# A change to a kernel

A Trainium2 kernel in raw Bass. Each change is traced through the code before it is run; then its result is given, and at the end why.

## The inputs

From the reference program:

~~~python
D_MODEL = 1024
BATCH = 1
SEQ = 512
DEPTH = 2
GRID_W = 64
EPS = 1e-6
Q_BLOCK = 128
ROPE_THETA = 10000.0
NEG_INF = -1e30
N_GROUPS = 4
GROUP_WIDTH = D_MODEL // N_GROUPS
MIX_WIDTH = N_GROUPS * GROUP_WIDTH
D_FF = 256 * ((8 * D_MODEL // 3 + 255) // 256)
NA_HEAD_DIM = 64
NA_HEADS = GROUP_WIDTH // NA_HEAD_DIM
NA_KH = 8
NA_KW = 16
MLA_HEADS = 4
MLA_V = GROUP_WIDTH // MLA_HEADS
MLA_NOPE = 64
MLA_ROPE = 32
MLA_Q_RANK = D_MODEL // 4
MLA_KV_RANK = D_MODEL // 8
DIFF_HEADS = 4
DIFF_V = GROUP_WIDTH // DIFF_HEADS
DIFF_QK = DIFF_V // 2
GQA_HEADS = 4
GQA_KV_HEADS = 2
GQA_DIM = GROUP_WIDTH // GQA_HEADS
T5_BUCKETS = 32
T5_MAX_DIST = 128
A_IN = 3 * NA_HEADS * NA_HEAD_DIM
B_IN = MLA_Q_RANK + MLA_KV_RANK + MLA_ROPE
C_IN = 3 * DIFF_HEADS * DIFF_V
D_IN = (GQA_HEADS + 2 * GQA_KV_HEADS) * GQA_DIM
IN_WIDTH = A_IN + B_IN + C_IN + D_IN
IN_SPLITS = [A_IN, A_IN + B_IN, A_IN + B_IN + C_IN]
DEPTH_2 = 1
D_MIX = D_MODEL
D_GROUP = D_MIX // 4
HEAD_DIM = 64
def setup_inputs(seed=0):
    out = dict(first_inputs(seed))
    for name, value in second_inputs(seed + 1).items():
        if name != "x":
            out[name + "_2"] = value
    return out
def setup_inputs(seed=0):
    import zlib
    import numpy as np
    out = dict(_drawn_inputs(seed))
    spreads = {}
    factors = {'na_q_norm': 2.801,
     'na_k_norm': 3.006,
     'mla_q_lat_norm': 3.06,
     'mla_q_norm': 3.273,
     'mla_k_norm': 2.911,
     'diff_q_norm': 3.804,
     'diff_k_norm': 3.815,
     'gqa_q_norm': 3.039,
     'b_forget_2': 46.28,
     'rwkv_w2_2': 8.0,
     'rwkv_a0_2': 4.501,
     'rwkv_a2_2': 4.441,
     'rwkv_ln_g_2': 5.867,
     'rwkv_ln_b_2': 8.0,
     'lru_conv_b_2': 4.053,
     'lru_b_a_2': 64.0,
     'lru_b_x_2': 50.524}
    for name, (base, spread) in spreads.items():
        noise = np.random.default_rng([zlib.crc32(name.encode()), seed]).standard_normal(out[name].shape)
        drawn = base * np.exp(spread * noise) if base else spread * noise
        out[name] = jnp.asarray(drawn.astype(out[name].dtype))
    for name, factor in factors.items():
        out[name] = (out[name] * factor).astype(out[name].dtype)
    return out
~~~

## The kernel

This version passes the check below. Parts that the changes do not touch are left out, as marked.

~~~python
from contextlib import ExitStack
import numpy as np
import concourse.bass as bass
from concourse import mybir
F32 = mybir.dt.float32
F32R = mybir.dt.float32r
ALU = mybir.AluOpType
ACT = mybir.ActivationFunctionType
AX = mybir.AxisListType
P = 128
D = 1024
S = 512
DEPTH = 2
GRID_W = 64
EPS = 1e-6
NEG = -1e30
G = D // 4
F = 256 * ((8 * D // 3 + 255) // 256)
KD = D // P
KF = F // P
T = S // P
# ... lines 22 to 26 left out
Q_RANK, KV_RANK = D // 4, D // 8
# ... lines 28 to 53 left out
PAN_FFN2 = PAN_OUT + D // PW
# ... lines 55 to 81 left out
    rest, last = diff[2 * T:], list(mla)
# ... lines 83 to 167 left out
def in2_step(kind, at, t=1):
# ... lines 169 to 208 left out
OUT_NORM = norm_at(DEPTH, 0)
def build_program(nc, A, out):
    ctx = ExitStack()
    with ctx:
# ... lines 213 to 242 left out
        ones = sb("ones", [P, P])
# ... lines 244 to 248 left out
        mean_sq = sb("mean_sq", [P, T])
        ssq_tok = sb("ssq_tok", [P, T])
        rstd_tok = sb("rstd_tok", [P, T])
        mean_next = sb("mean_next", [P, T])
        rstd_x = sb("rstd_x", [P, T])
        rstd_y = sb("rstd_y", [P, T])
        seg_ms = sb("seg_ms", [P, T, N_SEG])
        seg_rs = sb("seg_rs", [P, T, N_SEG])
        lat_ms = sb("lat_ms", [P, T, 2 * HEADS])
        lat_rs = sb("lat_rs", [P, T, 2 * HEADS])
        gn_ms = sb("gn_ms", [P, T, HEADS])
        mix_ms = sb("mix_ms", [P, 2, T, HEADS])
        mix_rs = sb("mix_rs", [P, 2, T, HEADS])
        gn_rs = sb("gn_rs", [P, T, HEADS])
        gn_eps = sb("gn_eps", [P, 1])
        top = sb("top", [P, 2, 2])
        total = sb("total", [P, 8])
        share = sb("share", [P, 8])
        ratio = sb("ratio", [P, 1])
        lam = sb("lam", [P, 4])
        junk = sb("junk", [P, G])
        gain_rope = sb("gain_rope", [P, 2, T, 2 * ROPE])
        rope_ms = sb("rope_ms", [P, T])
        proj = wide[:, 0:T * IN_W].rearrange("p (t n) -> p t n", t=T)
        x_tok = wide[:, 0:T * D].rearrange("p (t n) -> p t n", t=T)
        qk_T = work[:, :].rearrange("p (j s) -> p j s", j=KF)
        MQ_T, LAT_T, NA_T = 16, 16, 18
        assert LAT_T * S >= 4 * PAN and NA_T + 4 == KF
        def df_tile(l):
            return 4 * (slot(l, PAN_IN + N_IN - 1) == 0)
        def gq_tile(l):
            return 4 - df_tile(l)
        def mk_tile(l):
            return 8 + 4 * (slot(l, PAN_OUT) == 0)
        lat_T = [qk_T[:, LAT_T, :], qk_T[:, LAT_T + 1, :], wide[:, T * IN_W:T * IN_W + S]]
        mix_rows = mixed[:, :, :, :].rearrange("p a t n -> p (a t n)").rearrange("p (j s) -> p j s", j=4)
        silu, hid_full = probs, probsT
        x_gain = mix_rows[:, 0:2, :]
        sq_sum, rstd = mix_rows[:, 2, :], mix_rows[:, 3, :]
        sq_row, diag = probs, probsT[:, 0, :]
        sq_next, sq_next_row = rstd, probsT
        rstd_in, diag_in = sq_sum, probsT[:, 1, :]
        x_gains = wide[:, 0:KD * S].rearrange("p (k s) -> p k s", k=KD)
        def lat_squares(t, j):
            w = HEADS * (NOPE if j else QKD)
            if t % 2:
                return spare[:, 2 + j, 0:w]
            a = T * IN_W + S + j * HEADS * QKD
            return wide[:, a:a + w]
        KEY_ROPE = T * IN_W + S + HEADS * (QKD + NOPE)
        assert KEY_ROPE + T * ROPE <= KF * S
        key_rope = wide[:, KEY_ROPE:KEY_ROPE + T * ROPE].rearrange("p (t n) -> p t n", t=T)
        def squares_row(g, t):
            return (probs if t < 2 else probsT)[:, t % 2, :]
        def group_of(v, g):
            return v[:, :, GROUPS[g][0][1]:GROUPS[g][-1][1] + GROUPS[g][-1][2]]
        banks = ctx.enter_context(nc.psum_tensor("bank", [P, 8 * S], F32))
        bank = [banks[:, b * S:(b + 1) * S] for b in range(8)]
        def two_banks(b):
            return banks[:, b * S:(b + 2) * S].rearrange("p (j s) -> p j s", j=2)
        SCORE, TURNED, MIXED, MISC = 0, 2, 4, 6
        PAIR_TURNED, PAIR_MIXED = 4, 6
        OUT_BANKS = (4, 5, 7, 2), (0, 1, 3, 4)
        def out2_bank(d):
            return bank[(d + 2) % 4]
        def col(name, j=0, n=1):
            a = COLS[name][0] + j
            return cols[:, a:a + n]
        def value_half(mixer, h):
            return {"na": h % 2, "diff": h // 2 % 2, "gqa": h // 2, "mla": 1}[mixer] * HD
        def pair_probs(p):
            if p % RING == 2:
                return late_hi if p < FIRST["diff"] else qk_T[:, KF - 2:KF]
            return spare_hi[:, 0:2] if p % RING else probs[:, :, :]
        def pair_probsT(p):
            return spare_lo[:, 0:2] if p % 2 else probsT[:, :, :]
        def mix_of(mixer):
            if mixer == "gqa":
                return spare_hi[:, 2:4].rearrange("p a s -> p (a s)").rearrange("p (t n) -> p t n", t=T)
            return mixed[:, mixer == "diff"]
        def mix_gain(mixer, j):
            return col("diff_subln") if mixer == "diff" else col(mixer + "_beta", j)
        def operand(l, c):
            return at_layer(l, 3 * KD, c * KD)
        OPERAND_2 = DEPTH * 3 * KD
        def row(name):
            a, n = ROWS[name]
            return rows[:, a:a + n]
        const_loaded = sem("const_loaded")
        x_loaded = [sem(f"x_loaded{c}") for c in range(2)]
        first_gate_loaded = [sem(f"first_gate_loaded{c}") for c in range(2)]
        first_gate_hi = sem("first_gate_hi")
        first_gate_split = sem("first_gate_split")
        gain_loaded = sem("gain_loaded")
        layer_loaded = sem("layer_loaded")
        raw_loaded = [sem(f"raw_loaded{s}") for s in range(2)]
        hi_ready = [sem(f"hi_ready{s}") for s in range(2)]
        split_ready = [sem(f"split_ready{s}") for s in range(2)]
        ones_ready = sem("ones_ready")
        bias_ready = sem("bias_ready")
        x_turned = sem("x_turned")
        x_copied_act = sem("x_copied_act")
        x_copied_dve = sem("x_copied_dve")
        x_ready = sem("x_ready")
        sq_ready = sem("sq_ready")
        ssq_ready = sem("ssq_ready")
        mean_ready = sem("mean_ready")
        rstd_ready = sem("rstd_ready")
        sq_added = sem("sq_added")
        sq_next_ready = sem("sq_next_ready")
        sq_next_added = sem("sq_next_added")
        mean_next_ready = sem("mean_next_ready")
        rstd_next_ready = sem("rstd_next_ready")
        diag_ready = sem("diag_ready")
        spread_done = sem("spread_done")
        gain_ready = sem("gain_ready")
        h_hi_ready = sem("h_hi_ready")
        h_ready = sem("h_ready")
        gate_scaled = sem("gate_scaled")
        pair_free = sem("pair_free")
        hid_whole = sem("hid_whole")
        hid_hi_ready = sem("hid_hi_ready")
        y_hi_ready = sem("y_hi_ready")
# ... lines 372 to 542 left out
        out2_added = sem("out2_added")
# ... lines 544 to 549 left out
        def parts(at, k, n, a=0):
# ... lines 551 to 571 left out
        def _(sp):
            x_cut = [slice(c * (D // 2), (c + 1) * (D // 2)) for c in range(2)]
# ... lines 574 to 588 left out
            def load_gate_up(l, f, i, tile, more=0, whole=True):
                take(l, i, more)
                for j, w in enumerate((w_gate[f], w_up[f])):
                    if j == 0 and not whole:
                        continue
                    sp.dma_start(raw[:, slot(l, i), j * D:(j + 1) * D].rearrange("p (k n) -> p k n", k=KD),
# ... lines 595 to 630 left out
            for l in range(DEPTH):
# ... lines 632 to 638 left out
                for c in range(D // PW):
# ... lines 640 to 657 left out
            for c in range(D // PW):
# ... lines 659 to 680 left out
        def _(pe):
# ... lines 682 to 687 left out
            def sums_of_squares(n, next_=None):
                pe.wait_ge(ones_ready, 1)
                pe.wait_ge(sq_added, (n + 1) * (KD - 1))
                for t in range(T):
                    last = pe.matmul(bank[MISC][:, t:t + 1], sq_sum[:, t * P:(t + 1) * P], ones[:, 0:1], start=True, stop=True)
                if next_ is not None:
                    pe.wait_ge(sq_next_added, (next_ + 1) * (KD - 1))
                    for t in range(T):
                        last = pe.matmul(bank[MISC][:, T + t:T + t + 1], sq_next[:, t * P:(t + 1) * P], ones[:, 0:1],
                                         start=True, stop=True)
                last.then_inc(ssq_ready, 1)
            def spread_roots(n, both):
                pe.wait_ge(diag_ready, n + 1)
                for b, d in ((MISC + 1, diag), (MISC, diag_in)) if both else ((MISC + 1, diag),):
                    for t in range(T):
                        cut = slice(t * P, (t + 1) * P)
                        last = pe.matmul(bank[b][:, cut], ones[:, :], d[:, cut], start=True, stop=True)
# ... lines 705 to 721 left out
            def gate_up(l, i, b, g, more=0, ready=None, between=None):
                split(l, i, more)
                pe.wait_ge(pair_free, g + 1)
                for j in range(2):
                    last = product(bank[2 * b + j][:, :], w_parts(slot(l, i), KD, P, slice(None), j * D), h_parts(), KD,
# ... lines 727 to 730 left out
            def first_gate_up():
# ... lines 732 to 749 left out
                product(bank[1][:, :], w_parts(0, KD, P, slice(None), D), h_parts(), KD).then_inc(gate_up_done, 1)
# ... lines 751 to 758 left out
            def ffn(l, f):
                c = 0 if f == 1 else 2
                for half in range(2):
                    first, g = ffn_first(f, half), hid_at(l, f, half)
                    if half == 0:
# ... lines 764 to 766 left out
                        else:
                            gate_up(l, first, 0, g, ready=operand(l, c), between=lambda: sums_of_squares(n, next_))
# ... lines 769 to 779 left out
            def project(l):
                for n in range(N_IN):
# ... lines 782 to 788 left out
                    for t in range(T):
# ... lines 790 to 799 left out
                        if m == 2:
                            sums_of_squares(norm_at(l, MIX_NORM))
            def turn(l, n):
# ... lines 803 to 810 left out
                b = bank[MISC + turn_bank(n)]
# ... lines 812 to 959 left out
            def project2():
                for m, (n, kind, at, t) in enumerate(IN2_STEPS):
# ... lines 962 to 978 left out
                    if m == 0:
                        sums_of_squares(norm_at(DEPTH - 1, NEXT_NORM), DEPTH - 1)
# ... lines 981 to 987 left out
            def lru_gate_products(ct):
# ... lines 989 to 992 left out
                for g, name in enumerate(("w_a", "w_x")):
                    for par in range(2):
                        rows_ = slice(par * HD, (par + 1) * HD)
                        last = pe.matmul(bank[MISC + g][rows_, :], small(name)[rows_, ct * HD:(ct + 1) * HD],
                                         lru_xc[rows_, ct, :], start=True, stop=True)
                last.then_inc(lru_gates, 1)
            def rwkv_rates(ct):
# ... lines 1000 to 1005 left out
                for g in range(2):
                    rows_ = slice(g * RW_LORA, (g + 1) * RW_LORA)
                    last = pe.matmul(bank[MISC + g][:, :], small("lora_w")[rows_, cut], rw_lora[rows_, :],
                                     start=True, stop=True)
                last.then_inc(lora_up, 1)
            def rwkv_key_sums():
                pe.wait_ge(kk_sq, 1)
                pe.wait_ge(rates_ready, 2)
                for ct in range(2):
                    last = pe.matmul(bank[MISC + ct][:, :], small("head_ones"), rw_norm[:, ct, :], start=True, stop=True)
# ... lines 1016 to 1025 left out
            def rwkv_bonus():
                pe.wait_ge(bonus_ready, 1)
                for t in range(T):
                    for ct in range(2):
                        last = pe.matmul(bank[MISC][:, t * HEADS:(t + 1) * HEADS], rw_bonus[:, ct, t * P:(t + 1) * P],
# ... lines 1031 to 1172 left out
            def rwkv_inverses():
# ... lines 1174 to 1181 left out
                for e in range(2):
                    halves(bank[MISC + e],
                           lambda r, z, par, ci, pair: pairs_a[e][r, par, (4 + 2 * ci + pair) * HD:(5 + 2 * ci + pair) * HD],
                           lambda r, z, par, ci, pair: vc_tok[r, 2 * e + ci, unit_cut(2 * pair + par)]).then_inc(fromv_done, 1)
                for v in range(1, LEVELS):
# ... lines 1187 to 1197 left out
                    if v in (1, 3):
# ... lines 1199 to 1202 left out
                        rwkv_pairs(v // 2, rw_rho, MISC)
# ... lines 1204 to 1259 left out
                    for par, pair, z, head in units if keep else []:
                        pe.matmul(bank[g % 2][par * HD:(par + 1) * HD, unit_cut(pair)], kappa_tok[rows_, c, head],
                                  vc_tok[rows_, c, head], start=(pair == 0), stop=False, skip_group_check=True)
                    if g < 2:
                        pe.wait_ge(pairs_taken, 2)
                        if g:
                            pe.wait_ge(wu_ready, 2)
                        rwkv_out_values(g)
                    if c:
                        if c > 2 and half == 0:
                            pe.wait_ge(y_ready, c - 2)
                            rwkv_out_values(c - 1)
                        rwkv_out(c - 1, 2 * half)
                    if g == 2:
                        pe.wait_ge(y_split, at_layer(DEPTH, 2 * len(MIXERS), 4))
                        pe.wait_ge(hi_ready[slot(DEPTH, PAN2_OUT)], used(DEPTH, PAN2_OUT) + 1)
                    if g >= 2:
                        out2_product(0, early[g - 2:g - 1], (0, 1), begin=(g == 2))
                    if keep:
                        pe.wait_ge(sa_ready, g + 1)
                        for par, pair, z, head in units:
                            last = pe.matmul(bank[g % 2][par * HD:(par + 1) * HD, unit_cut(pair)], beta_tok[rows_, c, head],
                                             sa_tok[rows_, e, unit_cut(z)], start=False, stop=True, skip_group_check=True)
                        last.then_inc(state_done, 1)
                    if c:
                        last = rwkv_out(c - 1, 2 * half + 1)
                        if half:
                            last.then_inc(y_done, 1)
                pe.wait_ge(y_ready, T - 2)
                rwkv_out_values(T - 1)
                pe.wait_ge(sa_ready, N_CHUNK)
                for h in range(HEADS):
                    last = rwkv_out(T - 1, h)
                last.then_inc(y_done, 1)
            project2()
            fox()
            stick()
            rwkv_inverses()
            rwkv_states()
            out2_product(1, early, (0, 1), begin=True)
            split(DEPTH, PAN2_OUT)
            out2_product(0, early, (2,))
            pe.wait_ge(gated, 1 + T)
            for j in range(2):
                turn_tokens(TURN2_OUT + j, [y_tok[:, i, j * P:(j + 1) * P] for i in range(T)], MISC + j)
            out2_product(1, early, (2,))
            split(DEPTH, PAN2_OUT + 1)
            pe.wait_ge(state_ready, N_CHUNK - 1)
            out2_product(2, early, (0, 1, 2), begin=True)
            pe.wait_ge(y_split, at_layer(DEPTH, 2 * len(MIXERS), 6))
            for d in range(KD):
                if d < 3:
                    last = out2_product(d, late, (0, 1, 2), end=True)
                else:
                    if d % 2 == 0:
                        split(DEPTH, PAN2_OUT + d // 2)
                    if d >= 4:
# ... lines 1317 to 1325 stand in the diff
                    if half and b in OUT_BANKS[0]:
                        pe.wait_ge(y_copied[0], OUT_BANKS[0].index(b) + 1)
# ... lines 1328 to 1336 stand in the diff
                at = slot(l, i)
                act.wait_ge(raw_loaded[at], (used(l, i, more) + 1) * 32)
                act.copy(w_hi[:, at, 0:n], raw[:, at, 0:n]).then_inc(hi_ready[at], 1)
            def square(n, k):
                if k >= 2:
                    act.wait_ge(sq_added, n * (KD - 1) + max(k - 2, 1))
                act.activation(sq_row[:, k % 2, :], xT[:, k, :], ACT.Square).then_inc(sq_ready, 1)
            def square_next(l, k):
                if k >= 2:
                    act.wait_ge(sq_next_added, l * (KD - 1) + max(k - 2, 1))
                act.activation(sq_next_row[:, k % 2, :], xT[:, k, :], ACT.Square, scale=col("final_norm", k))\
                    .then_inc(sq_next_ready, 1)
            def first_part(first, k, x):
                act.wait_ge(gain_ready, first + k + 1)
                act.copy(h_hi[:, k, :], x).then_inc(h_hi_ready, 1)
            def final_square(k):
                act.wait_ge(out2_added, k + 1)
                square(OUT_NORM, k)
            def inverse_root(to, x):
                act.activation(to, x, ACT.Ln)
# ... lines 1357 to 1363 stand in the diff
                    act.wait_ge(mean_next_ready, next_ + 1)
                    inverse_root(rstd_y[:, :], mean_next[:, :]).then_inc(rstd_next_ready, 1)
            def gate_up(l, g, b, at):
                act.wait_ge(gate_scaled, g + 1)
                act.activation(silu[:, b, :], silu[:, b, :], ACT.Silu).then_inc(silu_ready, 1)
            def hid_part(g, b, at):
                act.wait_ge(hid_whole, g + 1)
                act.copy(hid_hi_flat[:, at], hid_full[:, b, :]).then_inc(hid_hi_ready, 1)
            hid_hi_flat = hid_hi[:, :, :].rearrange("p k s -> p (k s)")
            def after_ffn(l, f, c):
                if f == 1:
                    split(l, PAN_IN + c, PAN)
                else:
                    split(l + 1, c, PAN)
            def ffn(l, f):
                for half in range(2):
                    first, g = ffn_first(f, half), hid_at(l, f, half)
                    if half == 0:
                        n, _, next_ = ffn_norm(l, f)
                        if n:
                            norm_root(n, next_)
                    def tile(j, i, next_):
                        at = bass.ds(i * (2 * S) + j * S, S) if i is not None else slice(j * S, (j + 1) * S)
                        turn_ = 0 if i is None else i * 2
                        more = 0 if i is None else i
                        gate_up(l, g + turn_ + j, j % 2, at)
                        split(l, first + j + 2, next_, more)
                        hid_part(g + turn_ + j, j % 2, at)
                    tile(0, None, PAN)
                    with act.Fori(0, (KH - 3) // 2) as i:
                        for j in (1, 2):
                            tile(j, i, PAN)
                    for j in (KH - 2, KH - 1):
                        tile(j, None, KH * P)
                    d = down_at(l, f, half)
                    if half == 0:
                        with act.Fori(0, KD // 2 - 1) as i:
                            for c in range(2):
                                act.wait_ge(down_done, d + i * 2 + c + 1)
                                split(l, first + KH + c + 2, KH * P, i)
                        for c in range(2):
                            act.wait_ge(down_done, d + KD - 2 + c + 1)
                            split(l, ffn_first(f, 1) + c, PAN)
                        continue
                    h = operand(l, 1) if f == 1 else operand(l + 1, 0)
                    n = norm_at(l, MIX_NORM if f == 1 else NEXT_NORM)
                    if f == 1:
                        act.wait_ge(layer_loaded, at_layer(l, 48, 48))
                    for k in range(KD):
                        act.wait_ge(down_done, d + k + 1)
                        if k + 2 < KD:
                            split(l, first + KH + k + 2, KH * P)
                        first_part(h, k, x_gain[:, k % 2, :])
                        square(n, k)
                        if f == 2:
                            square_next(l, k)
                        if k + 2 >= KD:
# ... lines 1421 to 1450 left out
            def out_splits(l, first, done, count, after, finish):
                for c in range(2, D // PW + (2 if after is None else 1)):
                    if c < D // PW or after is not None:
                        act.wait_ge(done, count + (c - 1) * (PW // P))
                        split(l, first + c if c < D // PW else after + c - D // PW, PAN)
# ... lines 1456 to 1480 left out
            def turn_copy(l, n):
                kind, t, _ = TURNS[n]
                act.wait_ge(turned, at_layer(l, N_TURNED, n + 1))
                whole = bank[MISC + turn_bank(n)]
# ... lines 1485 to 1555 left out
            def y_first_part(l, n):
                mixer, j = TURNS[n][0][2:], TURNS[n][1]
                act.wait_ge(turned, at_layer(l, N_TURNED, n + 1))
                act.activation(h_hi[:, 2 * MIX_AT[mixer] + j, :], bank[MISC + turn_bank(n)], ACT.Copy,
# ... lines 1560 to 1569 left out
            act.nop().then_inc(sq_ready, KD)
# ... lines 1571 to 1577 left out
            act.preload_act_table_set("natural_log_exp_and_others")
# ... lines 1579 to 1593 left out
            act.copy(w_hi[:, 0, D:PAN], raw[:, 0, D:PAN]).then_inc(hi_ready[0], 1)
            first_squares(1)
            first_squares(2).then_inc(ssq_ready, 1)
            first_copy(5)
            first_copy(6)
            act.wait_ge(mean_ready, 1)
            inverse_root(rstd_tok[:, :], mean_sq[:, :]).then_inc(rstd_ready, 1)
# ... lines 1601 to 1617 left out
            def project2():
                norm_root(norm_at(DEPTH - 1, NEXT_NORM), DEPTH - 1)
                act.wait_ge(diag_ready, spread_at(DEPTH - 1, NEXT_NORM) + 1)
                for m, (n, kind, at, t) in enumerate(IN2_STEPS):
# ... lines 1622 to 1635 left out
                    if m == LAST_GATE:
                        act.preload_act_table_set("natural_log_exp_and_others")
# ... lines 1638 to 1647 left out
            def lru_sigmoids(ct):
                act.wait_ge(lru_gates, ct + 1)
                act.activation(lru_r[:, ct, :], bank[MISC][:, :], ACT.Sigmoid, bias=col2("lru_b_a_2", ct))
                act.activation(lru_i[:, ct, :], bank[MISC + 1][:, :], ACT.Sigmoid, bias=col2("lru_b_x_2", ct))\
# ... lines 1652 to 1671 left out
            def rwkv_sigmoids(ct):
                act.wait_ge(lora_up, ct + 1)
                act.activation(rw_ld[:, ct, :], bank[MISC][:, :], ACT.Sigmoid, bias=col2("rwkv_w0_2", ct))
                act.activation(rw_a[:, ct, :], bank[MISC + 1][:, :], ACT.Sigmoid, bias=col2("rwkv_a0_2", ct))\
# ... lines 1676 to 1758 left out
            def out_first_parts():
                for j in range(2):
                    act.wait_ge(turn2, TURN2_OUT + j + 1)
                    act.copy(h_hi[:, 4 + j, :], bank[MISC + j][:, :]).then_inc(y_hi_ready, 1)
# ... lines 1763 to 1775 left out
            def rwkv():
                for e in range(2):
                    act.wait_ge(fromv_done, e + 1)
                    act.copy(from_v[:, e, :], bank[MISC + e][:, :]).then_inc(fromv_ready, 1)
# ... lines 1780 to 1803 left out
            norm_root(OUT_NORM)
            act.drain()
            for t in range(T):
                act.wait_ge(y_turned, t + 1)
                act.activation(x_tok[:, t, 0:D // 2], bank[OUT_BANKS[0][t]][:, :], ACT.Copy, scale=rstd_tok[:, t:t + 1])\
                    .then_inc(y_copied[0], 1)
        @block.vector
        def _(dve):
            dve.memset(gn_eps[:, :], GN_EPS)
            dve.memset(ones[:, :], 1.0).then_inc(ones_ready, 1)
# ... lines 1814 to 1817 left out
            dve.nop().then_inc(sq_added, KD - 1)
# ... lines 1819 to 1824 left out
            def gained(first, k, to, gain, more=None):
                dve.tensor_scalar(to, xT[:, k, :], gain, more, ALU.mult, ALU.bypass if more is None else ALU.mult)\
                    .then_inc(gain_ready, 1)
            def second_part(first, k, x):
                dve.wait_ge(h_hi_ready, first + k + 1)
                dve.tensor_tensor(h_lo[:, k, :], x, h_hi[:, k, :].bitcast(F32), ALU.subtract).then_inc(h_ready, 1)
            def add_square(n, k):
                dve.wait_ge(sq_ready, n * KD + k + 1)
                if k == 0:
                    return
                if k > 1:
                    dve.drain()
                dve.tensor_tensor(sq_sum, sq_row[:, 0, :] if k == 1 else sq_sum, sq_row[:, k % 2, :], ALU.add)\
                    .then_inc(sq_added, 1)
            def add_square_next(l, k):
                dve.wait_ge(sq_next_ready, l * KD + k + 1)
                if k == 0:
                    return
                if k > 1:
                    dve.drain()
                dve.tensor_tensor(sq_next, sq_next_row[:, 0, :] if k == 1 else sq_next, sq_next_row[:, k % 2, :], ALU.add)\
                    .then_inc(sq_next_added, 1)
            def mean_of_squares(n):
                dve.wait_ge(ssq_ready, n + 1)
                dve.tensor_scalar(mean_sq[:, :], bank[MISC][:, 0:T] if n else ssq_tok[:, :], 1.0 / D, EPS, ALU.mult, ALU.add).then_inc(mean_ready, 1)
            def diagonal(to, root):
                for t in range(T):
                    last = dve.tensor_scalar(to[:, t * P:(t + 1) * P], ident[:, :], root[:, t:t + 1], None, ALU.mult)
                return last
            def norm_root(n, q, next_=None):
                mean_of_squares(n)
                dve.wait_ge(rstd_ready, n + 1)
                if next_ is not None:
                    dve.tensor_tensor(mean_next[:, :], rstd_x[:, :], rstd_x[:, :], ALU.mult)
                    dve.drain()
                    dve.scalar_tensor_tensor(mean_next[:, :], bank[MISC][:, T:2 * T], 1.0 / D, mean_next[:, :], ALU.mult, ALU.mult)
                    dve.drain()
                    dve.tensor_scalar(mean_next[:, :], mean_next[:, :], EPS, None, ALU.add).then_inc(mean_next_ready, 1)
                    diagonal(diag_in, rstd_x)
                    dve.wait_ge(rstd_next_ready, next_ + 1)
                    dve.tensor_tensor(rstd_tok[:, :], rstd_x[:, :], rstd_y[:, :], ALU.mult)
                    dve.drain()
                diagonal(diag, rstd_tok).then_inc(diag_ready, 1)
                dve.wait_ge(spread_done, q + 1)
                dve.tensor_copy(rstd, bank[MISC + 1][:, :])
                if next_ is not None:
                    dve.tensor_copy(rstd_in, bank[MISC][:, :])
                dve.drain()
            def norm_out(l):
                for k in range(KD):
                    last = dve.scalar_tensor_tensor(xT[:, k, :], xT[:, k, :], col("final_norm", k), rstd_in,
                                                    ALU.mult, ALU.mult)
                last.then_inc(x_ready, 1)
                dve.drain()
            def final_tile(k):
                if k == 0:
                    return
# ... lines 1882 to 1889 stand in the diff
            hid_hi_flat = hid_hi[:, :, :].rearrange("p k s -> p (k s)")
            hid_lo_flat = hid_lo[:, :, :].rearrange("p k s -> p (k s)")
            def hidden(l, g, b, at, next_):
                dve.wait_ge(gate_up_done, g + 1)
                dve.tensor_tensor(silu[:, b, :], bank[2 * b][:, :], rstd, ALU.mult).then_inc(gate_scaled, 1)
                dve.wait_ge(silu_ready, g + 1)
                dve.tensor_tensor(hid_full[:, b, :], silu[:, b, :], bank[2 * b + 1][:, :], ALU.mult).then_inc(pair_free, 1)
                dve.drain()
                dve.tensor_tensor(hid_full[:, b, :], hid_full[:, b, :], rstd, ALU.mult).then_inc(hid_whole, 1)
                next_()
                dve.wait_ge(hid_hi_ready, g + 1)
                dve.tensor_tensor(hid_lo_flat[:, at], hid_full[:, b, :], hid_hi_flat[:, at].bitcast(F32), ALU.subtract)\
                    .then_inc(hid_ready, 1)
            def after_ffn(l, f, c):
                if f == 1:
                    split(l, PAN_IN + c, PAN)
                else:
                    split(l + 1, c, PAN)
            def ffn(l, f):
                for half in range(2):
                    first, g = ffn_first(f, half), hid_at(l, f, half)
                    if half == 0:
                        n, q, next_ = ffn_norm(l, f)
                        if n:
                            norm_root(n, q, next_)
                    def tile(j, i, next_):
                        at = bass.ds(i * (2 * S) + j * S, S) if i is not None else slice(j * S, (j + 1) * S)
                        turn_ = 0 if i is None else i * 2
                        more = 0 if i is None else i
                        hidden(l, g + turn_ + j, j % 2, at, lambda: split(l, first + j + 2, next_, more))
                    tile(0, None, PAN)
                    if half == 0 and f == 1 and l:
                        norm_out(l - 1)
                    with dve.Fori(0, (KH - 3) // 2) as i:
                        for j in (1, 2):
                            tile(j, i, PAN)
                    for j in (KH - 2, KH - 1):
                        tile(j, None, KH * P)
                    d = down_at(l, f, half)
                    def add(c, i):
                        turn_ = KD - 2 if i is None else i * 2
                        dve.wait_ge(down_done, d + turn_ + c + 1)
                        x = x_flat[:, bass.ds(i * (2 * S) + c * S, S)] if i is not None else xT[:, KD - 2 + c, :]
                        dve.scalar_tensor_tensor(x, bank[MIXED + c][:, :], 0.5, x, ALU.mult, ALU.add).then_inc(down_added, 1)
                    if half == 0:
                        with dve.Fori(0, KD // 2 - 1) as i:
                            for c in range(2):
                                add(c, i)
                                split(l, first + KH + c + 2, KH * P, i)
                        for c in range(2):
                            add(c, None)
                            split(l, ffn_first(f, 1) + c, PAN)
                        dve.drain()
                        continue
                    h = operand(l, 1) if f == 1 else operand(l + 1, 0)
                    n = norm_at(l, MIX_NORM if f == 1 else NEXT_NORM)
                    if f == 1:
# ... lines 1947 to 1969 left out
            def mean_square(ms, width):
                return dve.tensor_scalar(ms, ms, 1.0 / width, EPS, ALU.mult, ALU.add)
# ... lines 1972 to 2196 left out
            def y_second_part(l, n):
# ... lines 2198 to 2200 left out
                dve.scalar_tensor_tensor(h_lo[:, k, :], bank[MISC + turn_bank(n)], mix_gain(mixer, j),
# ... lines 2202 to 2272 left out
            def project_out(l, first, done, added, count, finish):
                for d in range(KD):
# ... lines 2275 to 2277 left out
                    if j == PW // P - 1 and c + 2 < D // PW:
                        split(l, first + c + 2, PAN)
                    if j or c + 2 >= D // PW:
                        for k in (d - 1, d) if c + 2 < D // PW else (d,):
# ... lines 2282 to 2311 left out
            dve.tensor_tensor(w_lo[:, 0, D:PAN], raw[:, 0, D:PAN], w_hi[:, 0, D:PAN].bitcast(F32), ALU.subtract)\
# ... lines 2313 to 2318 left out
            mean_of_squares(0)
# ... lines 2320 to 2324 left out
            dve.tensor_copy(rstd, bank[MISC + 1][:, :])
            dve.drain()
            dve.nop().then_inc(x_ready, 1)
            for l in range(DEPTH):
                ffn(l, 1)
                mean_of_squares(norm_at(l, MIX_NORM))
# ... lines 2331 to 2442 left out
            def rwkv_key_least():
                dve.wait_ge(kk_ss, 1)
                for ct in range(2):
                    last = dve.tensor_scalar(rw_norm[:, ct, :], bank[MISC + ct][:, :], 1e-12, None, ALU.max)
# ... lines 2447 to 2489 left out
            def bonus_out():
                dve.wait_ge(bonus_done, 1)
                dve.tensor_copy(bonus, bank[MISC][:, 0:T * HEADS].rearrange("p (t h) -> p t h", t=T))\
# ... lines 2493 to 2610 left out
            def rwkv_inverses():
# ... lines 2612 to 2616 left out
                for v in range(LEVELS):
# ... lines 2618 to 2636 left out
                    if v in (2, 4):
                        e = v // 2 - 1
                        dve.wait_ge(pairs_done, 3 + e)
                        for par in range(2):
                            last = masked(pairs_r[e][:, par, :], MISC + par, "incl_T")
                        last.then_inc(pairs_taken, 1)
            def out2_low_part(j):
                at, cut = slot(DEPTH, PAN2_OUT), slice(j * PAN // 4, (j + 1) * PAN // 4)
                dve.wait_ge(hi_ready[at], used(DEPTH, PAN2_OUT) + 1)
                last = dve.tensor_tensor(w_lo[:, at, cut], raw[:, at, cut], w_hi[:, at, cut].bitcast(F32), ALU.subtract)
                if j == 3:
                    last.then_inc(split_ready[at], 1)
            def rwkv_states():
                for g in range(N_CHUNK):
                    c, half = divmod(g, 2)
                    e, ci = divmod(c, 2)
                    rows_ = slice(half * HD, (half + 1) * HD)
                    sa = sa_tok[rows_, e, :].rearrange("p (a n) -> p a n", a=2)[:, :, ci * P:(ci + 1) * P]
                    u = u_tok[rows_, e, :].rearrange("p (a n) -> p a n", a=2)[:, :, ci * P:(ci + 1) * P]
                    if g < 2 or g == 4:
                        dve.wait_ge(wu_ready, e + 1)
                    if g:
                        dve.wait_ge(sa_done, g)
                        dve.scalar_tensor_tensor(sa, two_banks(RW_SA)[rows_, :, 0:P], -1.0, u, ALU.mult, ALU.subtract)\
                            .then_inc(sa_ready, 1)
                    else:
                        dve.tensor_scalar(sa, u, -1.0, None, ALU.mult).then_inc(sa_ready, 1)
                    keep = g + 1 < N_CHUNK
                    if g and keep:
                        dve.tensor_tensor(decayed.rearrange("p (z n) -> p z n", z=2),
                                          states[:, g, :].rearrange("p (z n) -> p z n", z=2), spread(tail[:, :, g], HD), ALU.mult)
                    dve.drain()
                    if keep:
                        dve.wait_ge(state_done, g + 1)
                    for pair in range(2 if keep else 0):
                        to, add = states[:, g + 1, unit_cut(pair)], bank[g % 2][:, unit_cut(pair)]
                        if g:
                            last = dve.scalar_tensor_tensor(to, add, tail[:, pair, g:g + 1], decayed[:, unit_cut(pair)],
                                                            ALU.mult, ALU.add)
                        else:
                            last = dve.tensor_scalar(to, add, tail[:, pair, g:g + 1], None, ALU.mult)
                    if keep:
                        last.then_inc(state_ready, 1)
                    if 2 <= g < 6:
                        out2_low_part(g - 2)
                    if half and c > 1:
                        out_gate(c - 2)
                out_gate(T - 2)
                out_gate(T - 1)
            dve.wait_ge(small_loaded, 16 * 10)
            norm_root(norm_at(DEPTH - 1, NEXT_NORM), spread_at(DEPTH - 1, NEXT_NORM), DEPTH - 1)
            project2()
            dve.wait_ge(in2_done, N_IN2)
            fox()
            stick()
            rwkv_inverses()
            rwkv_states()
            split(DEPTH, PAN2_OUT + 1, PAN)
# ... lines 2695 to 2701 stand in the diff
                dve.tensor_scalar(x_tok[:, t, D // 2:D], bank[OUT_BANKS[1][t]][:, :], rstd_tok[:, t:t + 1], None, ALU.mult)\
                    .then_inc(y_copied[1], 1)
def qk_scale(mixer):
    return float({"na": HD, "diff": DQK, "gqa": HD, "mla": QKD}[mixer]) ** -0.5
def small_tables():
    p, f = np.arange(P)[:, None], np.arange(P)[None, :]
    s, t = p % CHUNK, np.arange(CHUNK)[None, :]
    levels = [(s >> (v + 1) == t >> (v + 1)) & (s >> v & 1 == 0) & (t >> v & 1 == 1) for v in range(LEVELS)]
    feat = np.arange(G)
    sel = (feat[:, None] // HD == np.arange(HEADS)[None, :]).reshape(2, P, HEADS).transpose(1, 0, 2).reshape(P, -1)
    parts = {"levels": np.concatenate(levels, 1), "strict_T": s < t, "incl_T": s <= t, "eye": s == t,
             "causal_add": np.where(f <= p, 0.0, NEG), "strict_add": np.where(p < f, 0.0, NEG), "strict_mul": p < f,
             "suffix": np.where(p >= f, -1.0, 0.0), "minus": np.full((P, P), -1.0),
             "head_ones": p // HD == f // HD, "head_sel": sel,
             "chunk_keep": np.tile(np.arange(S) % CHUNK != 0, (P, 1))}
    return np.ascontiguousarray(np.concatenate([parts[k].astype(np.float32) for k in list(SMALL)[:len(parts)]], 1))
def tables():
    def angles(pos, dim):
        inv = np.exp(np.float32(-np.log(10000.0)) * np.arange(0, dim, 2, dtype=np.float32) / np.float32(dim))
        return pos.astype(np.float32)[:, None] * inv[None, :].astype(np.float32)
    t = np.arange(S)
    seq, by_row, by_col = angles(t, ROPE), angles(t // GRID_W, HD // 2), angles(t % GRID_W, HD // 2)
    def signed(ang):
        return (np.concatenate([np.cos(ang), np.cos(ang)], 1), np.concatenate([-np.sin(ang), np.sin(ang)], 1))
    (cm, sm), (cr, sr), (cc, sc) = signed(seq), signed(by_row), signed(by_col)
    rope = np.concatenate([cm, sm, cr, cc, sr, sc], 1).astype(np.float32)
    rope = np.ascontiguousarray(rope.reshape(T, P, -1).transpose(1, 0, 2))
    qc, kc = np.arange(P)[:, None] % GRID_W, np.arange(GRID_W)[None, :]
    start = np.clip(qc - NA_KW // 2, 0, GRID_W - NA_KW)
    na_mask = np.where((kc >= start) & (kc < start + NA_KW), 0.0, NEG).astype(np.float32)
    return {"ident": np.eye(P, dtype=np.float32), "rope": rope, "na_mask": na_mask}
def t5_places():
    rel = np.arange(T5_W)[None, :] - (S - P) - np.arange(P)[:, None]
    n = np.abs(rel)
    half, exact = 16, 8
    ratio = np.log(np.maximum(n, 1).astype(np.float32) / np.float32(exact)) / np.float32(np.log(128 / exact))
    large = np.minimum(exact + (ratio.astype(np.float32) * np.float32(half - exact)).astype(np.int32), half - 1)
    return np.where(rel > 0, half, 0) + np.where(n < exact, n, large)
def lay_out(inputs):
    a = {k: np.asarray(v) for k, v in inputs.items()}
    arrays = {n: np.ascontiguousarray(a[n]) for n in (
        "x", "ffn1_w_gate", "ffn1_w_up", "ffn1_w_down", "ffn2_w_gate", "ffn2_w_up", "ffn2_w_down", "w_in", "w_out",
        "mla_w_uq", "mla_w_ukv")}
    def columns(v, n):
        v = np.tile(v, (1, max(1, P * n // v.shape[1])))
        return v.reshape(DEPTH, n, P).transpose(0, 2, 1)
    for side in "qk":
        gain = a[f"mla_{side}_norm"]
        a[f"mla_{side}_col"] = np.concatenate([gain[:, 0:NOPE], np.ones((DEPTH, P - NOPE), gain.dtype)], 1)
    arrays["cols"] = np.ascontiguousarray(np.concatenate([columns(a[k], n) for k, (_, n) in COLS.items()], 2))
    arrays["first_gain"] = np.ascontiguousarray(np.concatenate([a["ffn1_norm"], a["norm_g_2"]], 0)
                                                .reshape(DEPTH + 1, KD, P).transpose(0, 2, 1))
    init = np.array([[0.8 - 0.6 * np.exp(-0.3 * l)] for l in range(DEPTH)])
    given = {"lambda_init": init.astype(np.float32), "one_less_init": (1.0 - init).astype(np.float32),
             "diff_lambda": a["diff_lambda"].reshape(DEPTH, -1)}
    arrays["rows"] = np.ascontiguousarray(np.concatenate([given.get(k, a.get(k)) for k in ROWS], 1))
    rpb = a["na_rpb"]
    rel = np.zeros((DEPTH, 2, GRID_W, HEADS, NA_M, GRID_W), np.float32)
# ... lines 2760 to 2777 left out
def kernel(**inputs):
# ... lines 2779 to 2784 left out
    out = nc.dram_tensor("out_0", (1, S, D), F32, kind="ExternalOutput").ap()
# ... lines 2786 to 2788 left out
~~~

## The check

Each version is built for the chip and then run in the instruction-level simulator with its race detector on. The run must end, and the outputs must be finite and agree with the reference within bounds. A version can fail by a data race, a semaphore race, a deadlock, NaN or inf, wrong values, a read of memory that it has not written, or a refusal by the build. The simulator fills memory that was never written with NaN and refuses most reads of bytes that still belong to an earlier tile.

## Change 1, to the kernel above

~~~diff
--- before.py
+++ after.py
@@ -1317,9 +1317,9 @@
                         pe.wait_ge(out2_added, d - 3)
                     last = out2_product(d, range(KD), (0, 1, 2), begin=True, end=True)
                 last.then_inc(out2_done, 1)
-            def turn_out(half):
+            def turn_out(half, tiles_):
                 pe.wait_ge(y_scaled, (half + 1) * KD // 2)
-                for t in range(T):
+                for t in tiles_:
                     b = OUT_BANKS[half][t]
                     if half == 0 and b < 4:
                         pe.wait_ge(out2_added, KD // 2 + (b - 2) % 4 + 1)
@@ -1328,9 +1328,17 @@
                     for j in range(4):
                         last = pe.transpose(bank[b][:, j * P:(j + 1) * P], xT[:, half * 4 + j, t * P:(t + 1) * P], ident[:, :])
                     last.then_inc(y_turned, 1)
-            turn_out(0)
-            sums_of_squares(OUT_NORM)
-            turn_out(1)
+            def token_sums(squares_, at):
+                for t in range(T):
+                    last = pe.matmul(bank[MISC][:, at + t:at + t + 1], squares_[:, t * P:(t + 1) * P], ones[:, 0:1], start=True, stop=True)
+                last.then_inc(ssq_ready, 1)
+            pe.wait_ge(sq_added, (OUT_NORM + 1) * (KD - 1) - 1)
+            token_sums(sq_sum, 0)
+            turn_out(0, range(T - 1))
+            pe.wait_ge(sq_ready, (OUT_NORM + 1) * KD)
+            token_sums(sq_row[:, (KD - 1) % 2, :], T)
+            turn_out(0, (T - 1,))
+            turn_out(1, range(T))
         @block.scalar
         def _(act):
             def split(l, i, n, more=0):
@@ -1357,7 +1365,8 @@
                 act.drain()
                 return act.activation(to, to, ACT.Exp, scale=-0.5)
             def norm_root(n, next_=None):
-                act.preload_act_table_set("natural_log_exp_and_others")
+                if n < OUT_NORM:
+                    act.preload_act_table_set("natural_log_exp_and_others")
                 act.wait_ge(mean_ready, n + 1)
                 inverse_root((rstd_tok if next_ is None else rstd_x)[:, :], mean_sq[:, :]).then_inc(rstd_ready, 1)
                 if next_ is not None:
@@ -1882,8 +1891,9 @@
                 if k > 1:
                     dve.drain()
                 dve.wait_ge(sq_ready, OUT_NORM * KD + k + 1)
-                dve.tensor_tensor(sq_sum, sq_row[:, 0, :] if k == 1 else sq_sum, sq_row[:, k % 2, :], ALU.add)\
-                    .then_inc(sq_added, 1)
+                if k < KD - 1:
+                    dve.tensor_tensor(sq_sum, sq_row[:, 0, :] if k == 1 else sq_sum, sq_row[:, k % 2, :], ALU.add)\
+                        .then_inc(sq_added, 1)
                 for j in (0, 1) if k == 1 else (k,):
                     dve.tensor_scalar(xT[:, j, :], xT[:, j, :], col2("final_g_2", j), None, ALU.mult).then_inc(y_scaled, 1)
             x_flat = xT[:, :, :].rearrange("p k s -> p (k s)")
@@ -2695,7 +2705,11 @@
             for j in range(2):
                 turned_part(j, 4, MISC + j)
             project_out(DEPTH, PAN2_OUT, out2_done, out2_added, 0, final_tile)
-            mean_of_squares(OUT_NORM)
+            dve.wait_ge(ssq_ready, OUT_NORM + 1)
+            dve.tensor_scalar(mean_sq[:, :], bank[MISC][:, 0:T], 1.0 / D, EPS, ALU.mult, ALU.add)
+            dve.drain()
+            dve.wait_ge(ssq_ready, OUT_NORM + 2)
+            dve.scalar_tensor_tensor(mean_sq[:, :], bank[MISC][:, T:2 * T], 1.0 / D, mean_sq[:, :], ALU.mult, ALU.add).then_inc(mean_ready, 1)
             dve.wait_ge(rstd_ready, OUT_NORM + 1)
             for t in range(T):
                 dve.wait_ge(y_turned, T + t + 1)
~~~

### Trace

1. The hunks in order.
- H1 (PE): `turn_out` takes a list `tiles_`. Touches `y_scaled`, `out2_added`, `y_copied[0]`, `y_turned` and banks `OUT_BANKS = (4, 5, 7, 2), (0, 1, 3, 4)`.
- H2 (PE): `sums_of_squares(OUT_NORM)` is replaced by two `token_sums`. The first goes from `sq_sum` into `bank[MISC][:, 0:4]`, the second from `sq_row[:, 1, :]` into `bank[MISC][:, 4:8]`. Each increments `ssq_ready`. New waits on `sq_added` and `sq_ready`. Half 0 is split into tiles 0..2 and tile 3.
- H3 (ACT): the table preload is skipped for `n == OUT_NORM`.
- H4 (DVE): `final_tile` drops the add of square k = 7 and its `sq_added` increment.
- H5 (DVE): `mean_of_squares(OUT_NORM)` becomes two reads of bank 6, with waits on `ssq_ready` at N+1 and N+2, where N = OUT_NORM.

Constants: KD = 8, T = 4, MISC = 6.

2. Count of `sq_added`. `final_tile` now increments for k = 1..6, six times on a base of 7N. PE waits for `(OUT_NORM + 1) * (KD - 1) - 1` = 7N+6, which the k = 6 add reaches. ACT's `square(n, k)` waits for 7N + max(k-2, 1), at most 7N+5 for k = 7. All of these are reachable, so no hang comes from this semaphore. `sq_sum` holds squares 0..6 at 7N+6 and is not written afterwards.

3. Count of `sq_ready`. PE waits for `(OUT_NORM + 1) * KD` = 8N+8, the increment on ACT's Square of k = 7, which writes `sq_row[:, 7 % 2, :]` = slot 1. The second `token_sums` reads slot 1 after that wait. The final ACT copies write `x_tok`, in `wide`, so no printed line writes `probs` later. The sum is (squares 0..6)/D + EPS + square 7/D, the same value as before. The scaling of `xT[:, 7, :]` still sits behind `dve.wait_ge(sq_ready, OUT_NORM * KD + k + 1)`.

4. Is bank 6 free for the first `token_sums`, now earlier in the stream? Its last printed use is `turn_tokens(TURN2_OUT + j, ..., MISC + j)`, read by ACT `out_first_parts` and DVE `turned_part(j, 4, MISC + j)`. PE has passed `pe.wait_ge(y_split, at_layer(DEPTH, 2 * len(MIXERS), 6))`. On DVE, `turned_part` precedes `project_out`, whose `sq_added` increment PE waits on. The body of `turned_part` is left out. `out2_bank(d)` uses banks 0..3 only. Nothing printed puts another reader on bank 6 at that point.

5. The dropped `pe.wait_ge(ones_ready, 1)`. Earlier calls of `sums_of_squares` on PE's own queue executed that wait long before, and `ones` is written once by the memset.

6. The PE tail by hand.
- Wait 7N+6, then four matmuls write columns 0..3 of bank 6, and `ssq_ready` becomes N+1.
- `turn_out(0, range(3))`: wait `y_scaled` >= 4, then banks 4, 5, 7. None has b < 4, so there is no `out2_added` wait. `y_turned` becomes 1..3.
- Wait `sq_ready` >= 8N+8, then four matmuls write columns 4..7 of bank 6, and `ssq_ready` becomes N+2.
- Tile 3 goes to bank 2 with a wait on `out2_added` >= 4 + 0 + 1 = 5, and `y_turned` becomes 4.
- Half 1 goes to banks 0, 1, 3, 4, with bank 4 waiting on `y_copied[0]` >= 1.

The order of the `y_turned` increments is unchanged. The second group's `start=True` clears written-bits over bank 6 but not data, as the Trainium skill, "PSUM — Partial Sum Buffer", states. Each matmul is a single start/stop group, so columns 0..3 keep their values.

7. The DVE tail. `project_out` finishes first, with `final_tile(7)` waiting on `sq_ready` >= 8N+8 and then scaling `xT[:, 7, :]`. Next come `dve.wait_ge(ssq_ready, OUT_NORM + 1)`, met long before, and `dve.tensor_scalar(mean_sq[:, :], bank[MISC][:, 0:T], ...)`. This read of bank 6 covers all 128 partitions. It has no increment attached.

8. Is that read ordered against the second `token_sums`, which writes `bank[MISC][:, 4:8]` on all 128 partitions?
- PE's waits between the two groups are `y_scaled` >= 4 and `sq_ready` >= 8N+8. The first is incremented by DVE in `final_tile(3)`, before the read. The second comes from ACT, whose waits (`out2_added`, `sq_added`) also come from DVE instructions before the read. So nothing makes PE's write wait for the read.
- In the other direction, DVE waits only for N+1 before the read. Its earlier waits on PE are `out2_done`, all incremented before either group. The N+2 wait comes after the read. So nothing makes the read wait for the second group.
- The columns differ, but the bank and quadrants are the same. The Trainium skill, "PSUM — Partial Sum Buffer", states that two engines on one bank and quadrant collide even at different addresses, and that guards must go by bank and quadrant.
- Both engines are released by the same event, `sq_ready` reaching 8N+8. PE then issues four N = 1 matmuls while DVE runs one `tensor_scalar` on `xT` and then the read.

In the old code, `sums_of_squares` wrote both column ranges before its single `ssq_ready` increment, which ordered all writes before any read. That order is gone, and the pair is an unordered PE write and DVE read on bank 6.

9. Is `ssq_ready` itself ambiguous? The N+1 and N+2 increments sit on matmuls of one engine. The Trainium skill, "TensorE: Matmul & The Clock Gate", states that matmuls finish in program order. Each wait value names one increment. No later wait on this semaphore is printed.

10. The `mean_sq` chain on DVE. The first write is followed by `dve.drain()` before the second instruction reads it. `scalar_tensor_tensor` has one PSUM input and one SBUF input, which is legal. `mean_ready` still gains exactly one. ACT's earlier read of `mean_sq` was acknowledged through `rstd_ready` in the previous `norm_root`.

11. The skipped preload. ACT `project2` has `if m == LAST_GATE: act.preload_act_table_set("natural_log_exp_and_others")`. Which set is active after the sigmoids and later stages depends on lines left out. The printed lines show no fault here.

12. Deadlock. PE's `sq_ready` wait needs ACT's square 7, which needs `out2_added` 8 and `sq_added` 7N+5. Both come from DVE work that depends only on `out2_done`, issued earlier on PE. `y_copied[0]` needs ACT's `norm_root`, which needs `mean_ready`, which needs N+2, issued before half 1. No cycle forms.

13. Weighing. Counts, values and operands hold. The one fault shown by printed lines is step 8: the DVE read of `bank[MISC][:, 0:T]` and the PE writes to `bank[MISC][:, T:2 * T]` share bank 6 with no order either way, on every schedule. A pass would need the detector to judge by bytes alone or by actual overlap in time. The forecast is a data race, as a PSUM bank conflict on bank 6.

Verdict before the run: it fails with a data race (chance of passing: 25 in 100).

### Result

The version failed with a data race.

~~~text
PsumBankConflict: PSUM bank conflict (core 0): DVE READ(bank) and the earlier PE WRITE(bank) both use PSUM bank 6, partitions 0-31, and nothing orders them: the earlier instruction is PE instruction #12026 and engine DVE is only synchronized with PE instructions through #12010.
Prior Instruction I-9621 :  PE Matmult out=[dt.float32@bank_set+3079:[[4096, 128], [1, 1]]] in=[dt.float32@ones_66_set:[[128, 128], [1, 1]], dt.float32@probs_63_set+896:[[1024, 128], [1, 128]]] start_tensor_calc=True stop_tensor_calc=True tile_size=(128, 128) tile_position=(0, 0)  update:S[ssq_ready]++1
Current Instruction I-15719 : DVE TensorScalarPtr wait:S[ssq_ready]>=8 out=[dt.float32@mean_sq_72_set:[[4, 128], [1, 4]]] in=[dt.float32@bank_set+3072:[[4096, 128], [1, 4]], 0.0009765625, 0.000001] op0=AluOpType.mult reverse0=False op1=AluOpType.add reverse1=False apply_transpose=False is_tensor_scalar_addr=False is_scalar_tensor_tensor=False is_tensor_tensor_scan=False negate_second_output=False 
~~~

## Trying a fix

Step 8 found this: I-9621, PE #12026, writes `bank_set+3079`, column 7 of bank 6, from `probs`. I-15719 reads columns 0 to 3 after `ssq_ready` >= 8, which covers PE only through #12010. The second sums need another bank, so that the early read stays.

~~~diff
--- before.py
+++ after.py
@@ -1329,15 +1329,17 @@
                         last = pe.transpose(bank[b][:, j * P:(j + 1) * P], xT[:, half * 4 + j, t * P:(t + 1) * P], ident[:, :])
                     last.then_inc(y_turned, 1)
-            def token_sums(squares_, at):
+            def token_sums(squares_, b):
                 for t in range(T):
-                    last = pe.matmul(bank[MISC][:, at + t:at + t + 1], squares_[:, t * P:(t + 1) * P], ones[:, 0:1], start=True, stop=True)
+                    last = pe.matmul(bank[b][:, t:t + 1], squares_[:, t * P:(t + 1) * P], ones[:, 0:1], start=True, stop=True)
                 last.then_inc(ssq_ready, 1)
             pe.wait_ge(sq_added, (OUT_NORM + 1) * (KD - 1) - 1)
-            token_sums(sq_sum, 0)
+            token_sums(sq_sum, MISC)
             turn_out(0, range(T - 1))
             pe.wait_ge(sq_ready, (OUT_NORM + 1) * KD)
-            token_sums(sq_row[:, (KD - 1) % 2, :], T)
+            token_sums(sq_row[:, (KD - 1) % 2, :], OUT_BANKS[1][2])
             turn_out(0, (T - 1,))
-            turn_out(1, range(T))
+            turn_out(1, (0, 1))
+            pe.wait_ge(mean_ready, OUT_NORM + 1)
+            turn_out(1, (2, 3))
         @block.scalar
         def _(act):
@@ -2710,5 +2712,5 @@
             dve.drain()
             dve.wait_ge(ssq_ready, OUT_NORM + 2)
-            dve.scalar_tensor_tensor(mean_sq[:, :], bank[MISC][:, T:2 * T], 1.0 / D, mean_sq[:, :], ALU.mult, ALU.add).then_inc(mean_ready, 1)
+            dve.scalar_tensor_tensor(mean_sq[:, :], bank[OUT_BANKS[1][2]][:, 0:T], 1.0 / D, mean_sq[:, :], ALU.mult, ALU.add).then_inc(mean_ready, 1)
             dve.wait_ge(rstd_ready, OUT_NORM + 1)
             for t in range(T):
~~~

Bank 6 is then written only before N+1. Bank 3 last held `out2_bank(5)`, whose reader precedes `out2_added` 8, on which square 7 and so `sq_ready` 8N+8 wait. Its new reader increments `mean_ready`, which PE awaits before transposing into bank 3. That wait needs only the already issued N+2, so no cycle forms. The skipped table preload, resting on left-out lines, is the main remaining risk. Chance of passing: 86 in 100.

The patched version passed the check.

The run confirms that the second sums on bank 3 cure the fault; the patched version was not run on a chip. "needs only the already issued N+2" is too narrow: `mean_ready` also needs N+1 and the end of DVE's `project_out`, both upstream. That `out2_added` follows the bank 3 read is likely, resting on left-out lines. Given up is the overlap of the bank 3 transposes with the mean. The skipped preload was not tested alone.

## Why change 1 failed

The rule comes from the Trainium skill, "PSUM — Partial Sum Buffer": two engines on one bank and quadrant collide even at different columns, so an order, another bank or another quadrant must part them. Before the change, `sums_of_squares` incremented `ssq_ready` once, after its last write to that bank, and DVE read behind it. On a chip an overlap raises the collision error and can corrupt the read (not run).

The trace in hindsight. Step 8 decided it: it named the pair in the message. One sentence of step 8 is false: the replaced call `sums_of_squares(OUT_NORM)` passed no `next_`, so it wrote columns 0..3 alone, not both column ranges, before its single increment. The forecast does not rest on it. One sentence of step 12 is also false: the DVE work behind `sq_added` does not depend on `out2_done` alone, since each add in `final_tile` also waits for ACT's `sq_ready`. No cycle follows, because the adds up to 7N+5 need only squares 0..5 and `out2_added` 8 needs only squares 0..6, all of which ACT issues before square 7. The result settles the doubt in step 13: for two engines in one PSUM bank and quadrant, the detector judges by ordering, not by bytes or overlap in time. Step 4 rested on the left-out body of `turned_part`, and step 11 on left-out ACT lines about the active table set. The patched version keeps the first `token_sums` on bank 6 behind the same wait and keeps the preload skipped, and it passed, which supports step 4 in the simulator only. The trace named no second fault.

To carry over. When one group of matmuls into a PSUM bank is split into two groups with separate increments, check whether a reader released by the first increment shares a bank and quadrant with the second group's writes. Disjoint columns do not separate them; a different bank, a different quadrant or a wait does.
